# A change to a kernel

A Trainium2 kernel in raw Bass. Each change is traced through the code before it is run; then its result is given, and at the end why.

## The inputs

From the reference program:

~~~python
D_MODEL = 1024
BATCH = 1
SEQ = 512
DEPTH = 1
CHUNK = 64
N_HEADS = 8
HEAD_DIM = 64
D_ATTN = N_HEADS * HEAD_DIM
LEFT_CHUNKS = 8
BAND = (LEFT_CHUNKS + 1) * CHUNK
REL_CLIP = 128
N_REL = 2 * REL_CLIP + 1
D_CONV = D_MODEL // 2
CONV_W = 31
N_BRANCH = 2
D_IN = 2 * D_CONV + 3 * D_ATTN + N_BRANCH * D_MODEL
PEER_HEADS = 8
PEER_NKEYS = 128
PEER_N = PEER_NKEYS * PEER_NKEYS
PEER_DQ = 256
PEER_DH = PEER_DQ // 2
PEER_TOPK = 16
PEER_BLOCK = 128
EPS = 1e-6
NEG_INF = -1e30
kernel_name = 'hybrid_conv_chunkattn_peer_adaln'
_drawn_inputs = setup_inputs
def setup_inputs(seed: int = 0) -> dict:
    key = jax.random.key(seed)
    ks = jax.random.split(key, 24)
    f32 = jnp.float32
    def nrm(k, shape, scale):
        return jax.random.normal(k, shape, f32) * scale
    L, D = DEPTH, D_MODEL
    return {
        'x': nrm(ks[0], (BATCH, SEQ, D), 1.0),
        'c': nrm(ks[1], (BATCH, D), 1.0),
        'w_ada': nrm(ks[2], (L, D, 6 * D), 0.5 * D ** -0.5),
        'b_ada': nrm(ks[3], (L, 6 * D), 0.02),
        'norm1_g': 1.0 + nrm(ks[4], (L, D), 0.1),
        'norm2_g': 1.0 + nrm(ks[5], (L, D), 0.1),
        'w_in': nrm(ks[6], (L, D, D_IN), D ** -0.5),
        'conv_dw': nrm(ks[7], (L, CONV_W, D_CONV), CONV_W ** -0.5),
        'conv_b': nrm(ks[8], (L, D_CONV), 0.02),
        'conv_ln_g': 1.0 + nrm(ks[9], (L, D_CONV), 0.1),
        'conv_ln_b': nrm(ks[10], (L, D_CONV), 0.02),
        'w_conv_out': nrm(ks[11], (L, D_CONV, D), D_CONV ** -0.5),
        'q_norm_g': 1.0 + nrm(ks[12], (L, HEAD_DIM), 0.1),
        'k_norm_g': 1.0 + nrm(ks[13], (L, HEAD_DIM), 0.1),
        'rel_bias': nrm(ks[14], (L, N_HEADS, N_REL), 0.5),
        'w_attn_out': nrm(ks[15], (L, D_ATTN, D), D_ATTN ** -0.5),
        'w_out': nrm(ks[16], (L, D, D), D ** -0.5),
        'peer_wq': nrm(ks[17], (L, D, PEER_HEADS * PEER_DQ), D ** -0.5),
        'peer_keys': nrm(ks[18], (L, PEER_HEADS, 2, PEER_NKEYS, PEER_DH), PEER_DH ** -0.5),
        'peer_u': nrm(ks[19], (L, PEER_N, D), D ** -0.5),
        'peer_v': nrm(ks[20], (L, PEER_N, D), PEER_HEADS ** -0.5),
    }
def setup_inputs(seed=0):
    import zlib
    import numpy as np
    out = dict(_drawn_inputs(seed))
    spreads = {}
    factors = {'b_ada': 4.096,
     'norm1_g': 4.14,
     'norm2_g': 2.697,
     'conv_b': 8.0,
     'conv_ln_g': 4.216,
     'conv_ln_b': 23.077,
     'q_norm_g': 8.0,
     'k_norm_g': 8.0,
     'rel_bias': 4.995}
    for name, (base, spread) in spreads.items():
        noise = np.random.default_rng([zlib.crc32(name.encode()), seed]).standard_normal(out[name].shape)
        drawn = base * np.exp(spread * noise) if base else spread * noise
        out[name] = __import__('jax').numpy.asarray(drawn.astype(out[name].dtype))
    for name, factor in factors.items():
        out[name] = (out[name] * factor).astype(out[name].dtype)
    return out
~~~

## The kernel

This version passes the check below. Parts that the changes do not touch are left out, as marked.

~~~python
from contextlib import ExitStack
import numpy as np
import concourse.bass as bass
from concourse import mybir
ACT = mybir.ActivationFunctionType
ALU = mybir.AluOpType
AX = mybir.AxisListType
F32 = mybir.dt.float32
F32R = mybir.dt.float32r
U32 = mybir.dt.uint32
BF16 = mybir.dt.bfloat16
F16 = mybir.dt.float16
P = 128
T = 512
D = 1024
DC = D // P
# ... lines 17 to 21 left out
TAPS = 31
# ... lines 23 to 25 left out
NKEY = 128
LOWEST = -3.0e38
MASKED = -1e30
RING = 4
# ... lines 30 to 36 left out
GLU0, QK0, V0, MIX0 = 0, 8, 16, 20
GATES_FIRST = 5
MIX = []
# ... lines 40 to 50 left out
TB = 32
# ... lines 52 to 56 left out
ND = T - P
DT = ND // P
GT = DT
# ... lines 60 to 72 left out
G_TURNS = ND // TURN_TOKENS
# ... lines 74 to 95 left out
ADA = 6 * DC
ADA_FIRST = 2 * DC
SH_ROW = 4
QUAD = 4
ADA_ORDER = (8, 4, 9, 10, 5, 11, 6, 12, 7, 13, 14, 15)
assert sorted(ADA_ORDER) == list(range(SH_ROW, ADA_FIRST))
# ... lines 102 to 108 stand in the diff
            return ctx.enter_context(nc.sbuf_tensor("sb_" + name, shape, dt))
        def sem(name):
            return ctx.enter_context(nc.semaphore(name))
        w_hi = sb("w_hi", [P, RING, 1024], F32R)
        w_lo = sb("w_lo", [P, RING, 1024], F32R)
        act_hi = sb("act_hi", [P, DC, T], F32R)
        act_lo = sb("act_lo", [P, DC, T], F32R)
        mix_hi = sb("mix_hi", [P, DC, T], F32R)
        mix_lo = sb("mix_lo", [P, DC, T], F32R)
        stage = sb("stage", [P, RING, 1024])
        x = sb("x", [P, DC, T])
        wide = sb("wide", [P, DC, T])
# ... lines 121 to 123 left out
        htok = sb("htok", [P, D])
# ... lines 125 to 128 left out
        ident = const[:, 0:P]
# ... lines 130 to 144 left out
        y = at(2048, [CC, T])
        U_W = TAPS - 1 + T
# ... lines 147 to 152 left out
        cond2 = at(6272, [1024])
# ... lines 154 to 157 left out
        cond = at(0, [1024])
# ... lines 159 to 206 left out
        acc = at(10240, [1024])
# ... lines 208 to 214 left out
        oend = at(3 * 4 * ND, [DT, 1024])
# ... lines 216 to 228 left out
        bank = [ctx.enter_context(nc.psum_tensor(f"bank{b}", [P, 512], F32)) for b in range(8)]
        SB = bank[0:4]
        SHR, SHC = bank[0], bank[2]
        IDLE = bank[3], bank[0]
        STAT, XB = bank[1], (bank[2], bank[3])
        UB = bank[4:8]
# ... lines 235 to 249 left out
        cond_in = sem("cond_in")
# ... lines 251 to 257 left out
        gw_out = [sem(f"gw_out{i}") for i in range(2)]
        out_in = [sem(f"out_in{i}") for i in range(2)]
        w_round = sem("w_round")
# ... lines 261 to 266 stand in the diff
        sq_ok = sem("sq_ok")
        sa_ok = sem("sa_ok")
        sq_used = sem("sq_used")
# ... lines 270 to 282 left out
        v_sum = sem("v_sum")
# ... lines 284 to 321 left out
        row_in = [sem(f"row_in{i}") for i in range(ROWS)]
        row_used = sem("row_used")
        acc_zero = sem("acc_zero")
# ... lines 325 to 331 stand in the diff
        def sums_read(n):
            if n < QK0:
                return (sig_ok if n % 2 == 0 else u_ok), n // 2 + 1
            if n < V0:
                return sq_ok, DC + n - QK0 + 1
            if n < MIX0:
                return v_ok, n - V0 + 1
            if n < WOUT0:
                kind = MIX[n - MIX0]
                return (m_ok, kind[1] + 1) if kind[0] == "out" else (sig_ok, CC + 2 * kind[1] + kind[2] + 1)
# ... lines 342 to 344 left out
        def _(sp):
            for i in range(2):
                half = slice(i * DC // 2, (i + 1) * DC // 2)
                sp.dma_start(x[:, half, :], x_d[half].rearrange("c p t -> p c t")).then_inc(x_in[i], 16)
            def load(n, slot, src):
                if not isinstance(n, int) or n >= RING:
                    sp.wait_ge(w_split, n - RING + 1)
                return sp.dma_start(stage[:, slot, :], src.rearrange("a p n -> p (a n)"))
            def sh_load(k):
                sp.dma_start(sh_w[:, k, :], w_sh[k]).then_inc(sh_in[k], 16)
            def ada_load(n):
                if n >= 4:
                    sp.wait_ge(ada_used, n - 3)
                sp.dma_start(ada[:, n % 4, :], w_ada[n]).then_inc(ada_in[n % 4], 16)
            def front_load(n):
                load(n, n, w_front[n:n + 1]).then_inc(w_in[n], 16)
            sh_load(0)
            sh_load(1)
            sp.dma_start(const[:, :], const_d).then_inc(par_in, 16)
            sp.dma_start(cond, c_d.to_broadcast([P, D])).then_inc(cond_in, 16)
            for k in range(2, DC):
                sh_load(k)
            sp.dma_start(par[:, :], par_d).then_inc(par_in, 16)
# ... lines 368 to 376 left out
            with sp.Fori(1, FRONT // RING) as turn:
                for slot in range(RING):
                    load(turn * RING + slot, slot, w_front[bass.ds(turn * RING + slot, 1)]).then_inc(w_in[slot], 16)
            with sp.Fori(0, G_FIRST // RING) as turn:
                for slot in range(RING):
                    load(turn * RING + (FRONT + slot), slot, u_d[bass.ds(turn * RING + slot, 1)]).then_inc(w_in[slot], 16)
# ... lines 383 to 386 left out
            for q in range(G_FIRST, EARLY):
                load(FRONT + q, q % RING, u_d[q:q + 1]).then_inc(w_in[q % RING], 16)
# ... lines 389 to 391 left out
            load(FUSED, FUSED % RING, u_d[EARLY:EARLY + 1]).then_inc(w_in[FUSED % RING], 16)
# ... lines 393 to 395 left out
            def old_g(lap, s, first=False):
                tile_free(lap, first)
                sp.dma_start(tiles[s][0], g_d[bass.ds(lap, 1)].rearrange("a p n m -> p (a n m)")).then_inc(old_in[s], 16)
# ... lines 399 to 402 left out
            def old_a(lap, s, first=False):
# ... lines 404 to 406 left out
                sp.dma_start(a_old[s], a_d[bass.ds(lap * LAP, LAP)].rearrange("a p t -> p a t")).then_inc(at_in[s], 16)
            def lap_loads(lap, s, first=False, last=False):
                def unit_load(c, src):
                    slot = (STEP0 + c) % RING
                    load(lap * (3 * LAP) + (STEP0 + c), slot, src).then_inc(w_in[slot], 16)
                for k in range(LAP):
                    unit_load(3 * k, v_d[bass.ds(lap * LAP + k, 1)])
# ... lines 414 to 416 left out
                    if not (last and k == LAP - 1):
                        unit_load(3 * k + 1, u_d[bass.ds(lap * LAP + (EARLY + 1 + k), 1)])
                    if first and k == 0:
                        for i in range(2):
                            sp.wait_ge(gw_out[i], 16 * ND // TB // 2)
# ... lines 422 to 426 left out
                    if k == 1 and last:
                        sp.wait_ge(c_mul, 2 * LAP * (LAPS - 1))
                        sp.wait_ge(x2_out, 16)
                        sp.dma_start(xend, x2_d.rearrange("c p t -> p c t")).then_inc(x2_in, 16)
                    unit_load(3 * k + (1 if last and k == LAP - 1 else 2), v_d[bass.ds(lap * LAP + (EARLY + k), 1)])
# ... lines 432 to 436 left out
            for m in range(DC):
                sp.wait_ge(fin_ok, m + 1)
                sp.dma_start(out_d[m], xend[:, m, :]).then_inc(out_in[m % 2], 16)
            for i in range(2):
# ... lines 441 to 446 stand in the diff
                if h in (2, 3):
                    pool.wait_ge(qkn_ok, DC)
                elif h >= 4:
                    pool.wait_ge(sb_ok, PAIR * (h // 2 - 1))
                pool.dma_start(toeps[h % 4], toep_d[:, h, :]).then_inc(toep_in[h % 2], 16)
# ... lines 452 to 457 stand in the diff
                pool.dma_start(ada2[:, n % 2, :], w_ada[n - SH_ROW]).then_inc(ada2_in[n % 2], 16)
            pool.wait_ge(m_ok, DC)
            pool.dma_start(keys[:, :, :], keys_d).then_inc(keys_in, 16)
            def split_unit(n, slot):
                pool.wait_ge(w_round, n + 1)
                if isinstance(n, int):
                    pool.wait_ge(w_split, n)
                else:
                    pool.nop(nofuse=True)
                nc.gpsimd.tensor_tensor(w_lo[:, slot, :], stage[:, slot, :], w_hi[:, slot, :].bitcast(F32),
                                        ALU.subtract).then_inc(w_split, 1)
# ... lines 469 to 471 left out
            pool.dma_start(x2_d.rearrange("c p t -> p c t"), x[:, :, :]).then_inc(x2_out, 16)
# ... lines 473 to 477 left out
            v_rows_d = v_d.rearrange("j i d -> (j i) d")
            def gather(slot, which, k):
                pool.indirect_dma_start(row(slot), None, v_rows_d if which else u_rows_d,
# ... lines 481 to 487 left out
            for step_ in range(STEPS):
                for which in range(2):
                    for k in range(2):
                        pick = 2 * step_ + k + (0 if which else EARLY_DOTS)
                        if pick < PICKS:
                            if n >= ROWS:
                                pool.wait_ge(row_used, EARLY_DOTS + n - ROWS + 1)
                            elif n == 0:
                                pool.wait_ge(g_ok, ND // 4)
# ... lines 497 to 500 left out
        def round_unit(act, n, slot):
# ... lines 502 to 505 left out
            nc.scalar.activation(w_hi[:, slot, :], stage[:, slot, :], ACT.Copy).then_inc(w_round, 1)
        @block.scalar
        def _(act):
            act.dma_start(cond_col, c_d.rearrange("o (p k) -> (o p) k", k=DC)).then_inc(condc_in, 16)
            act.wait_ge(condc_in, 16)
            nc.scalar.activation(cond_col, cond_col, ACT.Silu).then_inc(condc_ok, 1)
            squares = 0
            def square(src, used):
# ... lines 514 to 516 left out
                nc.scalar.activation(sq[:, squares % 2, :], src, ACT.Square).then_inc(sq_ok, 1)
# ... lines 518 to 526 left out
            act.wait_ge(cond_in, 16)
            nc.scalar.activation(cond, cond, ACT.Silu).then_inc(cond_ok, 1)
            act.wait_ge(ones_ok, 2)
            nc.scalar.activation(small[:, 42:43], ones[:, 0:1], ACT.Sqrt).then_inc(rt_early, 1)
            def token_roots(n):
                act.wait_ge(ms_ok, n)
                nc.scalar.activation(small[:, 32:32 + TT], small[:, 32:32 + TT], ACT.Sqrt, scale=1.0 / D, bias=small[:, 41:42]
# ... lines 534 to 538 left out
            nc.scalar.activation(sh_row, SHR[0:1, 0:SH_ROW * P], ACT.Copy).then_inc(sh_cp, 1)
            round_unit(act, 2, 2)
            hi = 0
            def norm_chunk(m, done, scale, shift):
                nonlocal hi
                act.wait_ge(n_pre, done + m + 1)
                nc.scalar.activation(wide[:, m, :], wide[:, m, :], ACT.Identity, scale=scale, bias=shift
                                     ).then_inc(a_pre, 1)
                act.wait_ge(a_pre, done + m + 1)
                nc.scalar.activation(act_hi[:, m, :], wide[:, m, :], ACT.Copy).then_inc(a_hi, 1)
                hi += 1
            for m in range(DC):
# ... lines 551 to 553 left out
                if m == 0:
                    round_unit(act, QUAD - 1, QUAD - 1)
                    act.dma_start(selt, selt_d).then_inc(selt_in, 16)
            def evac(n):
                pb = UB[n % 4][:, :]
# ... lines 559 to 565 left out
                elif n < V0:
                    nc.scalar.activation(wide[:, n - QK0, :], pb, ACT.Copy).then_inc(qk_ok, 1)
                    square(pb, squares - 1)
            for n in range(V0 + 1):
                if n >= 1:
                    evac(n - 1)
# ... lines 572 to 577 stand in the diff
                else:
                    act.wait_ge(w_used, MIX0)
                nc.scalar.activation(vtok[:, tt, :], UB[tt][:, :], ACT.Copy).then_inc(v_ok, 1)
            for s in range(HEADS * TT + LAG + 1):
# ... lines 582 to 586 left out
                if s in AHEAD:
                    round_unit(act, MIX0 + AHEAD.index(s), (MIX0 + AHEAD.index(s)) % RING)
                r = s - LAG
                if 0 <= r < HEADS * TT:
# ... lines 591 to 595 left out
                    nc.scalar.activation(pt[:, h % 2, 0:q + 1, q * P:(q + 1) * P],
                                         UB[r % 2][:, 0:n].rearrange("p (b q) -> p b q", q=P),
                                         ACT.Copy).then_inc(pt_ok, 1)
                if r in [PAIR * k + BEHIND - 2 for k in range(1, TT)]:
                    pair = r // PAIR - 1
                    act.wait_ge(o_ok, PAIR * (pair + 1))
                    nc.scalar.activation(mix_hi[:, CC + pair, :], UB[2 + pair % 2][:, :], ACT.Copy).then_inc(a_hi, 1)
                    hi += 1
# ... lines 604 to 612 stand in the diff
                    _, m, br = kind
                    act.wait_ge(w_used, n + 1)
                    nc.scalar.activation(gate[:, m, :] if br else wide[:, m, :], UB[n % 4][:, :], ACT.Sigmoid).then_inc(sig_ok, 1)
            for n in range(MIX0, WOUT0):
# ... lines 617 to 619 left out
                if n > MIX0:
# ... lines 621 to 626 left out
                if n == Y_OUT - 2:
                    for i in range(CC):
                        act.wait_ge(y_nrm, i + 1)
                        nc.scalar.activation(y[:, i, :], y[:, i, :], ACT.Silu, scale=col("ln_g", i),
                                             bias=col("ln_b", i)).then_inc(y_act, 1)
                        act.wait_ge(y_act, i + 1)
                        nc.scalar.activation(mix_hi[:, i, :], y[:, i, :], ACT.Copy).then_inc(a_hi, 1)
                        hi += 1
            def merged_round(m):
# ... lines 636 to 639 left out
                nc.scalar.activation(act_hi[:, m, :], wide[:, m, :], ACT.Copy).then_inc(a_hi, 1)
# ... lines 641 to 653 left out
            for m in range(DC):
                norm_chunk(m, DC, small[:, 16 + m:17 + m], mod[:, 3 * DC + m:3 * DC + m + 1])
                if m in (5, DC - 1):
                    half = int(m == DC - 1)
                    act.wait_ge(ht_ok, 4 * half + 4)
                    nc.scalar.activation(htok[:, half * 512:half * 512 + 512], XB[half][:, :], ACT.Copy).then_inc(ht_cp, 1)
            def wq_evac(c):
# ... lines 661 to 664 left out
                nc.scalar.activation(qf[:, c % 2, :], UB[n % 4][:, :], ACT.Copy).then_inc(qf_ok, 1)
            def ks_evac(c):
                act.wait_ge(ks_ok, c + 1)
                nc.scalar.activation(scores[:, :, c, :], XB[c % 2][:, :].rearrange("p (t k) -> p t k", t=TT),
                                     ACT.Copy).then_inc(sc_ok, 1)
# ... lines 670 to 678 left out
            nc.scalar.activation(rank_of.rearrange("p (r c) -> p r c", c=P),
                                 iota16.rearrange("p (r o) -> p r o", o=1).to_broadcast([P, TOPK, P]),
                                 ACT.Copy).then_inc(ro_ok, 1)
            def slab(t, per, b, first=False):
                q = t * per + b
                if not first:
# ... lines 685 to 688 left out
                    nc.scalar.activation(ga[:, k % 2, :], UB[k][:, 0:ND], ACT.Gelu).then_inc(ge_ok, 1)
                turns = t * (per // 4) + (FRONT // RING + 1 + (b + 3) // 4)
                round_unit(act, (q + (FRONT + 3), turns * 16), (b + 3) % RING)
                if not first:
                    act.wait_ge(ge_ok, q)
                    src, dst = ga[:, k % 2, :], a_d[bass.ds(q - 1, 1)].rearrange("a p t -> p (a t)")
                    act.dma_start(dst, src).then_inc(a_out[k % 2], 16)
            def list_copies(tt, pos):
                act.wait_ge(ijt_ok, tt + 1)
                for c in range(3):
                    src = UB[pos][:, c * P:(c + 1) * P]
                    if c < 2:
                        nc.scalar.activation(ijb[:, tt * TURN_BATCHES:(tt + 1) * TURN_BATCHES, c, :],
                                             src.rearrange("p (n t) -> p n t", t=HB), ACT.Copy).then_inc(ijt_cp, 1)
                    else:
                        nc.scalar.activation(wt[:, tt * P:(tt + 1) * P], src, ACT.Copy).then_inc(ijt_cp, 1)
# ... lines 705 to 712 left out
            def g_turn(it, first):
                for b in range(G_UNITS):
# ... lines 715 to 717 left out
                    for j in [2 * n + k for n in share(TURN_BATCHES, b) for k in range(2)]:
# ... lines 719 to 723 left out
                        nc.scalar.activation(gb[:, s, :, o:o + 4], bank[j % 4][:, :].rearrange("p (t j) -> p j t", t=4),
                                             ACT.Copy, scale=1.0 / GATE_UNIT).then_inc(g_cp, 1)
# ... lines 726 to 729 left out
            def c_high(idx, pos, unit):
                act.wait_ge(c_mul, idx + 1)
                act.wait_ge(w_used, unit - 3 * LAP + 1)
                nc.scalar.activation(mix_hi[:, pos % C_RING, 0:ND], cf[:, pos % 2, :], ACT.Copy).then_inc(c_hi, 1)
            def gelu_new(q, par, unit):
                act.wait_ge(w_used, unit + 1)
                nc.scalar.activation(ga[:, par, :], bank[6 + par][:, 0:ND], ACT.Gelu).then_inc(ge_ok, 1)
# ... lines 737 to 772 left out
            for lap in range(DOT_LAPS, LAPS):
                lap_ops(lap // 2, lap % 2, dots=False, last=(lap == LAPS - 1))
            for half in range(2):
# ... lines 776 to 782 stand in the diff
            def link(ins):
                count["step"] += 1
                ins.then_inc(step, 1)
# ... lines 786 to 790 left out
            def split_unit(n, slot):
                dve.wait_ge(w_round, n + 1)
                nc.vector.tensor_tensor(w_lo[:, slot, :], stage[:, slot, :], w_hi[:, slot, :].bitcast(F32),
                                        ALU.subtract).then_inc(w_split, 1)
            lo = 0
            def lo_part(dst, src, hi_ap):
                nonlocal lo
                dve.wait_ge(a_hi, lo + 1)
                nc.vector.tensor_tensor(dst, src, hi_ap.bitcast(F32), ALU.subtract).then_inc(a_lo, 1)
                lo += 1
            def ada_unit(n, src, by, arrived, value):
                dve.wait_ge(arrived, value)
                nc.vector.tensor_tensor_reduce(src, src, by, 1.0, 0.0, ALU.mult, ALU.add,
# ... lines 804 to 810 stand in the diff
            def ada_first(c):
                n = ADA_ORDER.index(c)
                ada_unit(c, ada[:, n % 4, :], cond, ada_in[n % 4], 16 * (n // 4 + 1))
# ... lines 814 to 830 left out
            def token_inverse(k):
# ... lines 832 to 837 left out
                for tt in range(TT):
                    nc.vector.tensor_scalar(rstd[:, tt * P:(tt + 1) * P], ident, small[:, 36 + tt:37 + tt], None, ALU.mult
# ... lines 840 to 853 left out
            dve.wait_ge(cond_ok, 1)
# ... lines 855 to 863 left out
            for m in range(DC):
# ... lines 865 to 868 left out
                lo_part(act_lo[:, m, :], wide[:, m, :], act_hi[:, m, :])
# ... lines 870 to 874 left out
            def conv(first, n):
                for k in range(first, min(first + n, CC * TAPS)):
                    pair, k2 = divmod(k, 2 * TAPS)
                    w, i = k2 // 2, 2 * pair + k2 % 2
                    src, wt = u[:, i, w:w + T], col("dw", i * TAPS + w)
                    if w == 0:
                        dve.wait_ge(u_ok, i + 1)
                        dve.wait_ge(msk_ok, 1)
                        ins = nc.vector.tensor_scalar(y[:, i, :], src, wt, col("conv_b", i), ALU.mult, ALU.add)
                    else:
                        dve.wait_ge(tap_ok, k - 1)
                        ins = nc.vector.scalar_tensor_tensor(out=y[:, i, :], in0=src, scalar=wt, in1=y[:, i, :],
                                                             op0=ALU.mult, op1=ALU.add)
                    ins.then_inc(tap_ok, 1)
                return first + n
            done = 0
            for n in range(MIX0):
                if QUAD - 2 <= n <= V0:
                    split_unit(n + 2, (n + 2) % RING)
                if n == V0:
                    split_unit(n + 3, (n + 3) % RING)
                j = n - 1
                if 0 <= j < QK0 and j % 2 == 1:
                    i = j // 2
                    dve.wait_ge(w_used, j + 1)
                    dve.wait_ge(sig_ok, i + 1)
# ... lines 901 to 907 stand in the diff
                                            ).then_inc(ms_ok, 1)
                    dve.wait_ge(rt_ok, 2)
                    nc.vector.reciprocal(rstd[0:16, :], rstd[0:16, :]).then_inc(ms_ok, 1)
                if n > V0:
                    for m in range((n - V0 - 1) * 3, min((n - V0) * 3, 8)):
                        dve.wait_ge(rb_ok, m + 1)
                        dve.wait_ge(qk_ok, m + 1)
                        nc.vector.scalar_tensor_tensor(out=wide[:, m, :], in0=wide[:, m, :],
# ... lines 916 to 924 stand in the diff
                nc.vector.tensor_tensor(mix_lo[:, CC + pair, :], UB[2 + pair % 2][:, :],
                                        mix_hi[:, CC + pair, :].bitcast(F32), ALU.subtract).then_inc(a_lo, 1)
                lo += 1
            for s in range(HEADS * TT + 4):
# ... lines 929 to 933 left out
                if s < HEADS * TT:
# ... lines 935 to 940 left out
                    link(nc.vector.tensor_tensor_reduce(sc(s), SB[s % 4][:, 0:n],
                                                        toeps[h % 4][:, T - n:T], 1.0, LOWEST, ALU.add, ALU.max,
# ... lines 943 to 951 left out
            def merge(m):
                n = MIX0 + MIX.index(("out", m))
                dve.wait_ge(w_used, n + 1)
                dve.wait_ge(sig_ok, CC + 2 * m + 2)
                a = mark(nc.vector.tensor_tensor(wide[:, m, :], wide[:, m, :], UB[n % 4][:, :], ALU.mult))
                b = mark(nc.vector.tensor_tensor(gate[:, m, :], gate[:, m, :], XB[m % 2][:, :], ALU.mult))
                dve.wait_ge(step, b)
# ... lines 959 to 964 stand in the diff
                done = conv(done, 6)
            dve.wait_ge(tap_ok, CC * TAPS)
            nc.vector.memset(small[:, 60:61], 0.0).then_inc(conv_ok, 1)
# ... lines 968 to 982 left out
            for n in range(Y_OUT, WOUT0):
# ... lines 984 to 986 left out
                if MIX[n - 1 - MIX0][0] == "out":
                    merge(MIX[n - 1 - MIX0][1])
# ... lines 989 to 991 left out
            assert ada_at == ADA_FIRST + WOUT0 - MIX0 and Y_SQ + 3 < Y_OUT
            for m in range(DC - 1):
                lo_part(act_lo[:, m, :], wide[:, m, :], act_hi[:, m, :])
            merge(DC - 1)
            lo_part(act_lo[:, DC - 1, :], wide[:, DC - 1, :], act_hi[:, DC - 1, :])
            n1 = ADA_FIRST + WOUT0 - MIX0
# ... lines 998 to 1145 left out
            dve.wait_ge(w_split, POOL_LAST)
# ... lines 1147 to 1160 left out
            def hot_batch(it, n, first):
# ... lines 1162 to 1166 left out
                nc.vector.tensor_tensor(hot_ij[s].rearrange("p c a i b -> p (c a) i b"), iota2.to_broadcast([P, HB, P, 2]),
                                        numbers.to_broadcast([P, HB, P, 2]), ALU.is_equal).then_inc(i2_ok, 1)
# ... lines 1169 to 1190 left out
            def c_low(idx, pos):
                dve.wait_ge(c_hi, idx + 1)
                nc.vector.tensor_tensor(mix_lo[:, pos % C_RING, 0:ND], cf[:, pos % 2, :],
                                        mix_hi[:, pos % C_RING, 0:ND].bitcast(F32), ALU.subtract).then_inc(c_lo, 1)
# ... lines 1195 to 1221 left out
            nc.vector.memset(acc, 0.0).then_inc(acc_zero, 1)
# ... lines 1223 to 1272 left out
                lap_ops(j, 1)
                lap_ops(j, 2)
            for lap in range(DOT_LAPS, LAPS):
# ... lines 1276 to 1282 stand in the diff
                    dve.wait_ge(t3_ok, m + 1)
                    nc.vector.scalar_tensor_tensor(out=xend[:, m, :], in0=bank[(m + 6) % 8][:, :],
                                                   scalar=mod[:, 5 * DC + m:5 * DC + m + 1], in1=xend[:, m, :],
                                                   op0=ALU.mult, op1=ALU.add).then_inc(fin_ok, 1)
        @block.tensor
        def _(pe):
# ... lines 1289 to 1295 left out
            def product(out, slot, dcs, rhs_hi, rhs_lo, col0=0, squares={}):
                for i, dc in enumerate(dcs):
                    for k in squares.get(i, ()):
                        sum_squares(k, CC)
                    w = slice(col0 + dc * P, col0 + (dc + 1) * P)
                    nc.tensor.matmul(out, w_hi[:, slot, w], rhs_hi[:, dc, :], start=(i == 0), stop=False)
                    nc.tensor.matmul(out, w_hi[:, slot, w], rhs_lo[:, dc, :], start=False, stop=False)
                    last = nc.tensor.matmul(out, w_lo[:, slot, w], rhs_hi[:, dc, :], start=False,
                                            stop=(i == len(dcs) - 1))
                return last
            def unit(n, squares={}):
                pe.wait_ge(w_split, n + 1)
                if n >= 4:
                    pe.wait_ge(*sums_read(n - 4))
                product(UB[n % 4][:, :], n % RING, range(DC), act_hi, act_lo, squares=squares).then_inc(w_used, 1)
            def chunk(n, width, dc, first_lo):
                pe.wait_ge(a_lo, first_lo + dc + 1)
                w = slice(dc * P, (dc + 1) * P)
                for j in range(n, n + width):
                    if dc == 0:
                        pe.wait_ge(w_split, j + 1)
                        if j >= 4:
                            pe.wait_ge(*sums_read(j - 4))
                    out = UB[j % 4][:, :]
                    nc.tensor.matmul(out, w_hi[:, j % RING, w], act_hi[:, dc, :], start=(dc == 0), stop=False)
# ... lines 1321 to 1347 left out
            def keep_warm(n, k):
                src = mix_hi[:, 0, :] if k else x[:, 0, :]
                for _ in range(n):
                    nc.tensor.matmul(IDLE[k][:, :], mix_hi[:, 0, 0:P] if k else ident, src, start=True, stop=True)
# ... lines 1352 to 1366 left out
            for dc in range(DC):
                chunk(0, QUAD, dc, 0)
            for n in range(QUAD, V0):
                unit(n)
                if n > QK0:
                    sum_squares(n - 1 - QK0, DC, sel[:, n - 1 - QK0, :], STAT[0:16, :])
# ... lines 1373 to 1379 stand in the diff
                if m >= 2:
# ... lines 1381 to 1390 stand in the diff
                    nc.tensor.matmul(UB[tt][:, :], act_hi[:, dc, t], w_lo[:, :, w], start=False, stop=False)
                    last = nc.tensor.matmul(UB[tt][:, :], act_lo[:, dc, t], w_hi[:, :, w], start=False,
                                            stop=(dc == DC - 1))
                    if tt >= 1 and dc % 3 == 1 and spreads < DC:
                        spread(spreads)
                        spreads += 1
                if tt < TT - 1:
                    last.then_inc(v_sum, 1)
# ... lines 1399 to 1412 left out
            def turned(r):
# ... lines 1414 to 1418 left out
                for b in range(att(r)[1] + 1):
                    last = nc.tensor.transpose(UB[r % 2][:, b * P:(b + 1) * P], sc(r)[:, b * P:(b + 1) * P], ident)
                last.then_inc(t_ok, 1)
            def outputs(r):
# ... lines 1423 to 1426 left out
                t = slice(q * P, (q + 1) * P)
# ... lines 1428 to 1443 left out
            def mix_unit(n):
                kind = MIX[n - MIX0]
# ... lines 1446 to 1451 left out
                pe.wait_ge(w_split, n + 1)
# ... lines 1453 to 1489 left out
            for m in range(DC + 2):
                if m < DC:
                    pe.wait_ge(a_pre, DC + m + 1)
                    nc.tensor.transpose(XB[m // 4][:, m % 4 * P:(m % 4 + 1) * P], wide[:, m, GT * P:(GT + 1) * P],
                                        ident).then_inc(ht_ok, 1)
# ... lines 1495 to 1503 left out
            def slab(t, per, b):
                q = t * per + b
                pe.wait_ge(w_split, q + (FRONT + 1))
# ... lines 1507 to 1514 left out
            def lists(tt, q):
# ... lines 1516 to 1521 left out
                nc.tensor.transpose(UB[(q + 2) % 4][:, 2 * P:3 * P], ijw[tt % 2][:, 2, :], ident).then_inc(ijt_ok, 1)
# ... lines 1523 to 1532 left out
            def g_turn(it, first):
                for b in range(G_UNITS):
                    if b == LIST_UNIT + 2 and it + 1 < DT:
                        pe.wait_ge(ijt_cp, 3 * it + 6)
                    slab(it, G_UNITS, G_FIRST + b)
                    if b == LIST_UNIT and it + 1 < DT:
                        lists(it + 1, it * G_UNITS + G_FIRST + b)
                    for t in [n * HB + k for n in share(TURN_BATCHES, b) for k in range(HB)]:
# ... lines 1541 to 1545 left out
                        for m in range(PARTS):
                            last = nc.tensor.matmul(bank[j % 4][:, (t % 4) * P:(t % 4 + 1) * P],
# ... lines 1548 to 1556 left out
            def new_slab(n, slot, par, gelus):
                pe.wait_ge(w_split, n + 1)
                pe.wait_ge(ge_ok, gelus)
                product(bank[6 + par][:, 0:ND], slot, range(DC), act_hi[:, :, 0:ND], act_lo[:, :, 0:ND]).then_inc(w_used, 1)
            def v_half(slot, c, half, first=False, final=False):
                w = slice(half * 512, half * 512 + 512)
                for tt in range(DT):
                    out, t = bank[half * DT + tt][:, :], slice(tt * P, (tt + 1) * P)
                    nc.tensor.matmul(out, mix_hi[:, c, t], w_hi[:, slot, w], start=first, stop=False)
                    nc.tensor.matmul(out, mix_hi[:, c, t], w_lo[:, slot, w], start=False, stop=False)
                    last = nc.tensor.matmul(out, mix_lo[:, c, t], w_hi[:, slot, w], start=False, stop=final)
                    if final:
                        last.then_inc(o_sum, 1)
                return last
            def v_slab(n, slot, idx, c, first=False):
                pe.wait_ge(w_split, n + 1)
# ... lines 1573 to 1583 stand in the diff
                v_half(slots[0], c, 0)
                pe.wait_ge(w_split, n + 2)
# ... lines 1586 to 1598 stand in the diff
            def lap_ops(j, off, first=False, last=False):
                lap = j * 2 + off
                for k in range(LAP):
# ... lines 1602 to 1614 left out
def layouts(i):
# ... lines 1616 to 1619 left out
    def cols(v):
        return np.asarray(v).reshape(-1, P).T
# ... lines 1622 to 1628 left out
    for kind in MIX:
        order.append(w_in[20 + DC * kind[2] + kind[1]] if kind[0] == "gate" else w_mix[kind[1]])
    order += list(units(w["w_out"][0])) + list(units(w["peer_wq"][0]))
    w_ada = w["w_ada"][0].T.reshape(ADA, P, D)
# ... lines 1633 to 1648 left out
    rel = np.clip(np.arange(P)[:, None] - np.arange(T)[None, :] + 384, -128, 128) + 128
    toep = w["rel_bias"][0][:, rel].transpose(1, 0, 2)
    keys = w["peer_keys"][0].reshape(2 * PH, NKEY, P).transpose(2, 0, 1)
    u = w["peer_u"][0].reshape(NKEY, NKEY, DC, P).transpose(1, 3, 2, 0).reshape(NKEY, P, D)
    v = w["peer_v"][0].reshape(NKEY, NKEY, D).transpose(1, 0, 2)
    return {
        "w_front": f(np.stack(order)), "w_sh": f(w["w_ada"][0][:, :SH_ROW * P].reshape(P, DC, SH_ROW * P).transpose(1, 0, 2)),
        "w_ada": f(w_ada[list(ADA_ORDER) + list(range(ADA_FIRST, ADA))]), "c": f(w["c"]), "par": f(par), "const": const,
        "selt": selt, "x": f(w["x"][0].T.reshape(DC, P, T)), "toep": f(toep), "keys": f(keys), "u": f(u), "v": f(v),
        "u_rows": f(w["peer_u"][0]),
    }
def kernel(**inputs):
# ... lines 1661 to 1663 left out
    nc = bacc.Bacc("TRN2", target_bir_lowering=False, num_devices=1)
    aps = [nc.dram_tensor(f"{k}_dram", a.shape, F32, kind="ExternalInput").ap() for k, a in arrays.items()]
    g_d = nc.dram_tensor("g_scratch", (NKEY // 4, P, ND // TB, 4 * TB), F32, kind="Internal").ap()
# ... lines 1667 to 1672 stand in the diff
~~~

## The check

Each version is built for the chip and then run in the instruction-level simulator with its race detector on. The run must end, and the outputs must be finite and agree with the reference within bounds. A version can fail by a data race, a semaphore race, a deadlock, NaN or inf, wrong values, a read of memory that it has not written, or a refusal by the build. The simulator fills memory that was never written with NaN and refuses most reads of bytes that still belong to an earlier tile. The race detector takes semaphore waits and drains, with what follows from them, as order. Queue order serves between TensorE's matmuls and transposes, except in the row-tile case below; on another engine it does not order a compute instruction's write after an earlier compute instruction's read, whatever the distance. It also counts as data races, when nothing orders them, two engines on one PSUM bank and 32-partition quadrant, reads included; two matmuls from different row tiles of one tiling mode into one bank and quadrant; and two Pool instructions in which different Q7 cores both read or both write the same 16 partitions, the cores being counted from each operand's start partition. A wait on an engine's compute instruction covers its earlier compute instructions. Most reads of SBUF or PSUM bytes last written under another tensor's name are refused, padding included.

## Change 1, to the kernel above

~~~diff
--- before.py
+++ after.py
@@ -102,7 +102,7 @@
 def att(s):
     pair, r = divmod(s, PAIR)
     return 2 * pair + r % 2, r // 2
-def block_program(nc, w_front, w_sh, w_ada, c_d, par_d, const_d, selt_d, x_d, toep_d, keys_d, u_d, v_d, u_rows_d, g_d, a_d, x2_d, out_d):
+def block_program(nc, w_front, w_sh, w_ada, c_d, par_d, const_d, selt_d, x_d, toep_d, keys_d, u_d, v_d, u_rows_d, g_d, a_d, x2_d, cond_d, out_d):
     ctx = ExitStack()
     with ctx:
         def sb(name, shape, dt=F32):
@@ -261,6 +261,8 @@
         w_split = sem("w_split")
         w_used = sem("w_used")
         cond_ok = sem("cond_ok")
+        cond_out = sem("cond_out")
+        cond2_in = sem("cond2_in")
         ada_used = sem("ada_used")
         mod_ok = sem("mod_ok")
         n_pre = sem("n_pre")
@@ -325,7 +327,7 @@
         w8_ok = sem("w8_ok")
         g8_ok = sem("g8_ok")
         o_sum = sem("o_sum")
-        o_cp = [sem(f"o_cp{i}") for i in range(2)]
+        o_cp = [sem(f"o_cp{i}") for i in range(DT)]
         i2_ok = sem("i2_ok")
         t3_ok = sem("t3_ok")
         fin_ok = sem("fin_ok")
@@ -441,6 +443,8 @@
                 sp.wait_ge(out_in[i], 16 * DC // 2)
         @block.gpsimd
         def _(pool):
+            pool.wait_ge(cond_ok, 1)
+            pool.dma_start(cond_d, cond[0:1, :]).then_inc(cond_out, 16)
             pool.wait_ge(sh_cp, 1)
             nc.gpsimd.memset(u[:, :, 0:TAPS - 1], 0.0).then_inc(msk_ok, 1)
             for h in range(HEADS):
@@ -452,6 +456,8 @@
                 pool.wait_ge(toep_in[h % 2], 16 * (h // 2 + 1))
                 nc.gpsimd.memset(toeps[h % 4][0:CHUNK, T - CHUNK:T], MASKED).then_inc(msk_ok, 1)
             pool.wait_ge(o_ok, HEADS * TT)
+            pool.wait_ge(cond_out, 16)
+            pool.dma_start(cond2, cond_d.to_broadcast([P, D])).then_inc(cond2_in, 16)
             for n in range(ADA_FIRST, ADA):
                 if n >= ADA_FIRST + 2:
                     pool.wait_ge(ada_used, n - 1 - SH_ROW)
@@ -572,6 +578,7 @@
                     round_unit(act, n + 3, (n + 3) % RING)
             act.wait_ge(ms_ok, 2)
             nc.scalar.activation(rstd[0:16, :], rstd[0:16, :], ACT.Sqrt).then_inc(rt_ok, 1)
+            act.wait_ge(cond_out, 16)
             for tt in range(TT):
                 if tt < TT - 1:
                     act.wait_ge(v_sum, tt + 1)
@@ -604,9 +611,6 @@
             act.wait_ge(o_ok, HEADS * TT)
             nc.scalar.activation(mix_hi[:, CC + 3, :], UB[3][:, :], ACT.Copy).then_inc(a_hi, 1)
             hi += 1
-            act.dma_start(cond2, c_d.to_broadcast([P, D])).then_inc(cond_in, 16)
-            act.wait_ge(cond_in, 32)
-            nc.scalar.activation(cond2, cond2, ACT.Silu).then_inc(cond_ok, 1)
             def mix_evac(n):
                 kind = MIX[n - MIX0]
                 if kind[0] == "gate":
@@ -776,7 +780,7 @@
                 for tt in (0, 2):
                     act.wait_ge(o_sum, half * DT + tt + 1)
                     nc.scalar.activation(oend[:, tt, half * 512:half * 512 + 512], bank[half * DT + tt][:, :],
-                                         ACT.Copy).then_inc(o_cp[half], 1)
+                                         ACT.Copy).then_inc(o_cp[tt], 1)
         @block.vector
         def _(dve):
             count = {"step": 0}
@@ -804,7 +808,7 @@
                                                mod[:, n:n + 1]).then_inc(ada_used, 1)
             def ada_rest(n):
                 if n == ADA_FIRST:
-                    dve.wait_ge(cond_ok, 2)
+                    dve.wait_ge(cond2_in, 16)
                 ada_unit(n, ada2[:, n % 2, :], cond2, ada2_in[n % 2], 16 * ((n - ADA_FIRST) // 2 + 1))
             nc.vector.memset(ones, 1.0).then_inc(ones_ok, 1)
             nc.vector.memset(small[:, 41:42], EPS).then_inc(ones_ok, 1)
@@ -901,7 +905,7 @@
                     nc.vector.tensor_tensor(u[:, i, TAPS - 1:], tmp[:, i % 2, :], UB[j % 4][:, :],
                                             ALU.mult).then_inc(u_ok, 1)
                 if n == V0:
-                    done = conv(done, 8)
+                    done = conv(done, 4)
                     dve.wait_ge(sq_used, 2 * DC)
                     count["ms"] += 1
                     nc.vector.tensor_scalar(rstd[0:16, :], STAT[0:16, :], 1.0 / HD, EPS, ALU.mult, ALU.add
@@ -916,9 +920,9 @@
                                                        scalar=small[:, 40:41] if m < 4 else col("kg"),
                                                        in1=XB[m % 2][:, :], op0=ALU.mult, op1=ALU.mult
                                                        ).then_inc(qkn_ok, 1)
-                        done = conv(done, 2)
+                        done = conv(done, (4, 3, 2, 3, 3, 2, 3, 2)[m])
                 if 4 <= n <= V0:
-                    done = conv(done, 6 if n < V0 else 5)
+                    done = conv(done, 6 if n < V0 else 3)
             def o_lo(pair):
                 nonlocal lo
                 dve.wait_ge(a_hi, lo + 1)
@@ -959,6 +963,7 @@
                 nc.vector.tensor_tensor(wide[:, m, :], wide[:, m, :], gate[:, m, :], ALU.add).then_inc(m_ok, 1)
             for n in range(MIX0, MIX0 + len(AHEAD)):
                 split_unit(n, n % RING)
+            done = conv(done, 4)
             o_lo(3)
             for n in range(MIX0, Y_SUM):
                 split_unit(n + 3, (n + 3) % RING)
@@ -1276,7 +1281,7 @@
                 lap_ops(lap // 2, lap % 2, dots=False, last=(lap == LAPS - 1))
             for half in range(2):
                 dve.wait_ge(o_sum, half * DT + 2)
-                nc.vector.tensor_copy(oend[:, 1, half * 512:half * 512 + 512], bank[half * DT + 1][:, :]).then_inc(o_cp[half], 1)
+                nc.vector.tensor_copy(oend[:, 1, half * 512:half * 512 + 512], bank[half * DT + 1][:, :]).then_inc(o_cp[1], 1)
                 if half == 0:
                     dve.wait_ge(x2_in, 16)
                 for m in range(half * DC // 2, (half + 1) * DC // 2):
@@ -1373,7 +1378,7 @@
             sum_squares(DC - 1, DC, sel[:, DC - 1, :], STAT[0:16, :])
             pe.wait_ge(selt_in, 16)
             pe.wait_ge(par_in, 32)
-            pe.wait_ge(w_split, MIX0)
+            pe.wait_ge(w_split, MIX0 - 1)
             def spread(m):
                 if m == 0:
                     pe.wait_ge(ms_ok, 3)
@@ -1381,10 +1386,23 @@
                     pe.wait_ge(qkn_ok, m - 1)
                 nc.tensor.matmul(XB[m % 2][:, :], selt[:, m * P:(m + 1) * P], rstd[0:16, :],
                                  start=True, stop=True).then_inc(rb_ok, 1)
+            def v_part(tt, s):
+                t, out = slice(tt * P, (tt + 1) * P), UB[tt][:, s.start * P:s.stop * P]
+                for dc in range(DC):
+                    w = slice(dc * P, (dc + 1) * P)
+                    nc.tensor.matmul(out, act_hi[:, dc, t], w_hi[:, s, w], start=(dc == 0), stop=False)
+                    nc.tensor.matmul(out, act_hi[:, dc, t], w_lo[:, s, w], start=False, stop=False)
+                    last = nc.tensor.matmul(out, act_lo[:, dc, t], w_hi[:, s, w], start=False, stop=(dc == DC - 1))
+                return last
             spreads = 0
             for tt in range(TT):
                 pe.wait_ge(*sums_read(V0 - 4 + tt))
                 t = slice(tt * P, (tt + 1) * P)
+                if tt == 0:
+                    v_part(tt, slice(0, RING - 1))
+                    pe.wait_ge(w_split, MIX0)
+                    v_part(tt, slice(RING - 1, RING)).then_inc(v_sum, 1)
+                    continue
                 for dc in range(DC):
                     w = slice(dc * P, (dc + 1) * P)
                     nc.tensor.matmul(UB[tt][:, :], act_hi[:, dc, t], w_hi[:, :, w], start=(dc == 0), stop=False)
@@ -1573,11 +1591,13 @@
                 pe.wait_ge(c_lo, idx + 1)
                 v_half(slot, c, 0, first)
                 v_half(slot, c, 1, first).then_inc(w_used, 1)
+            def turned_tile(m, tt):
+                src = oend[:, tt, m * P:(m + 1) * P] if tt < DT else acc[:, m * P:(m + 1) * P]
+                return nc.tensor.transpose(bank[(m + 6) % 8][:, tt * P:(tt + 1) * P], src, ident)
             def turned_out(m):
-                out = bank[(m + 6) % 8]
                 for tt in range(DT):
-                    nc.tensor.transpose(out[:, tt * P:(tt + 1) * P], oend[:, tt, m * P:(m + 1) * P], ident)
-                nc.tensor.transpose(out[:, ND:T], acc[:, m * P:(m + 1) * P], ident).then_inc(t3_ok, 1)
+                    turned_tile(m, tt)
+                turned_tile(m, GT).then_inc(t3_ok, 1)
             def last_slabs(n, slots, idx, c):
                 pe.wait_ge(w_split, n + 1)
                 pe.wait_ge(c_lo, idx + 1)
@@ -1586,13 +1606,22 @@
                 pe.wait_ge(c_lo, idx + 2)
                 v_half(slots[1], c + 1, 0, final=True)
                 v_half(slots[0], c, 1)
-                pe.wait_ge(o_cp[0], DT)
+                for tt in range(DT):
+                    pe.wait_ge(o_cp[tt], 1)
                 pe.wait_ge(row_used, 2 * PICKS)
                 for m in range(DC // 2):
                     turned_out(m)
                 v_half(slots[1], c + 1, 1, final=True)
-                pe.wait_ge(o_cp[1], DT)
-                for m in range(DC // 2, DC):
+                early = (DC // 2, DC // 2 + 1)
+                for tt in (GT, 0, 1):
+                    if tt < DT:
+                        pe.wait_ge(o_cp[tt], 2)
+                    for m in early:
+                        turned_tile(m, tt)
+                pe.wait_ge(o_cp[2], 2)
+                for m in early:
+                    turned_tile(m, 2).then_inc(t3_ok, 1)
+                for m in range(DC // 2 + 2, DC):
                     turned_out(m)
             new_slab(FUSED, FUSED % RING, 0, EARLY - 1)
             pe.wait_ge(g_cp, ND // 4)
@@ -1667,6 +1696,7 @@
     a_d = nc.dram_tensor("a_scratch", (EARLY, P, ND), F32, kind="Internal").ap()
     x2_d = nc.dram_tensor("x2_scratch", (DC, P, T), F32, kind="Internal").ap()
     out_d = nc.dram_tensor("out_dram", (DC, P, T), F32, kind="ExternalOutput").ap()
-    block_program(nc, *aps, g_d, a_d, x2_d, out_d)
+    cond_d = nc.dram_tensor("cond_scratch", (1, D), F32, kind="Internal").ap()
+    block_program(nc, *aps, g_d, a_d, x2_d, cond_d, out_d)
     r = run_bass_kernel_spmd(nc, [{f"{k}_dram": a for k, a in arrays.items()}], core_ids=[0])
     return np.ascontiguousarray(r.results[0]["out_dram"].reshape(1, D, T).transpose(0, 2, 1))
~~~

### Trace

1. The hunks, in order.
- `block_program` takes `cond_d`; the last hunk creates it as Internal DRAM `(1, D)` and passes it before `out_d`.
- New semaphores `cond_out`, `cond2_in`; `o_cp` grows from 2 to `DT` = (512-128)/128 = 3.
- Pool start: waits `cond_ok` ≥ 1, stores `cond[0:1, :]` to `cond_d`.
- Pool after `o_ok`: waits `cond_out`, loads `cond2` by broadcast, `cond2_in` +16.
- Scalar: `cond_out` wait before the vtok copies; the load and Silu of `cond2` removed.
- Scalar and vector output copies increment `o_cp[tt]`.
- Vector: `ada_rest` waits `cond2_in`; conv counts redistributed.
- Tensor: `w_split` wait lowered to `MIX0 - 1`; `v_part` for tt = 0; `turned_tile`, and a reordered tail in `last_slabs`.

2. The `cond_d` argument. Signature order `..., a_d, x2_d, cond_d, out_d`, call order `*aps, g_d, a_d, x2_d, cond_d, out_d`. They match. `cond_d` is (1, 1024), and `cond[0:1, :]` is [1,1024] fp32: equal shapes. `cond_d.to_broadcast([P, D])` has the form of `c_d.to_broadcast([P, D])`, where `c` is (1, D). Legal, no cast.

3. Store of `cond`. `cond = at(0, [1024])`; the Silu in place increments `cond_ok` to 1, and Pool waits for 1. `cond_ok` now has a single increment, so the value 1 is unambiguous. The other reader, `dve.wait_ge(cond_ok, 1)`, only reads. Does anything overwrite bytes 0..4095 of that region before the DMA has read it? The added `act.wait_ge(cond_out, 16)` stands before the `vtok` copies, which suggests vtok lies over `cond`; its declaration is left out. Other overlays, `u` or `tmp` for instance, are also left out. The Pool memset of `u[:, :, 0:TAPS-1]` follows the DMA on the same queue without waiting for its completion; if `u` covered `cond` it would already collide with the vector reads of `cond` in `ada_first`, which run in the front units while `u` is written. `y` at 2048 is in the same units as `cond2` at 6272 and `acc` at 10240; with [1024] fp32 as 4096 bytes, `y` = [CC, T] = 4*512*4 = 8192 bytes, spanning 2048..10240 if `at` counts bytes. That would put `cond2` inside `y`, so the units should be settled.

4. Units of `at`. `oend = at(3 * 4 * ND, [DT, 1024])`: 4*ND = 1536. `acc` at 10240 would be overlapped by `oend` from 4608 to 4608+3072 = 7680 in elements, or to 16896 in bytes. `acc` and `oend` are both live in the final transposes, so bytes would overlap: elements are the unit. In elements, `y` is 2048..4096, `cond` 0..1024, `cond2` 6272..7296. `U_W` = 542, so `u` takes 4*542 = 2168, and from 4096 would end at 6264, just below 6272. `vtok` = TT*512 = 2048 fits 0..2048, consistent with the wait placed before it. `cond` and `y` are disjoint, so conv writes do not touch `cond`.

5. The wait on `cond_out` by scalar and Pool. One DMA, one increment of 16, two waiters at 16; nothing clears it. No semaphore race. Deadlock? Pool issues the store after `cond_ok`, which scalar gives after `cond_in` (16) early in its program; neither depends on Pool. Pool's delayed start puts the `u` memset and toep loads after `cond_ok`, and those came after `sh_cp`, which scalar issues after `cond_ok` in its program. No cycle.

6. `cond_in` now has only the sync load of 16; the scalar's second +16 and its wait for 32 are gone together. `act.wait_ge(cond_in, 16)` stays. Does another reader of `cond_ok` ≥ 2 remain? The only printed one was in `ada_rest`, changed. The activation table was Silu there; removing it costs nothing, since `y` Silu later gets its table from placement.

7. Load of `cond2`. Formerly on scalar after `act.wait_ge(o_ok, HEADS*TT)`, followed by the `mix_hi[:, CC+3, :]` copy. Now on Pool after `pool.wait_ge(o_ok, HEADS * TT)`. What occupies 6272..7296 beforehand? Attention tiles, in left-out lines. With `o_ok` at 32, all attention products have completed, with them the pt reads. Scalar's pt copies feed products, hence ordered through `pt_ok` into `o_ok`. Vector's score and softmax work feeds the transposes and so `o_ok`. Does the new issuer lose order that scalar's queue alone supplied? The race detector does not treat scalar queue order as ordering a write after an earlier read, and this DMA is ordered after the attention accesses here by waits in any case; the chain through `o_ok` holds for both, except that scalar may have waited on further semaphores. Those of its printed waits before that point are upstream of `o_ok`, such as `o_ok` itself, `v_sum`, `ms_ok`.

8. Does the removed scalar wait on `cond_in` 32 gate anything else? Scalar no longer waits for the DMA before the gates; mix_evac writes `wide`, `gate`, not cond2. `gate`'s allocation is left out; its sigmoid write waits `w_used` n+1, after tensor's mix work. Later users of 6272..7296, such as `oend` (4608..7680), come far later, behind all `ada_rest` reads on vector and `ada_used` waits.

9. `ada_rest`: `if n == ADA_FIRST: dve.wait_ge(cond2_in, 16)`. First n is `ADA_FIRST` = 16, before the first read of `cond2`. Content: DRAM holds silu(c) in full after `cond_out` 16. The DRAM read after write is ordered by `pool.wait_ge(cond_out, 16)`. Values equal the former ones. Pool then issues `ada2` loads; vector's first `ada_rest` waits for both. `o_ok` 32 does not need `ada_rest`. No cycle.

10. Conv total. It must reach CC*TAPS = 124. Calls in the n loop: for n in 4..V0 = 4..16: n = 4..15 gives 12*6 = 72, n = 16 now 4 + 3 = 7. Sum 79. n = 17..19: m ranges 0-2, 3-5, 6-7; counts 4+3+2+3+3+2+3+2 = 22. Sum 101. Then 4 after AHEAD split: 105. Then `conv(done, 6)` in `for n in range(MIX0, Y_SUM)`. Before: 72+8+5+16 = 101, the same 101 before the mix. So the added 4 goes on top and conv is capped by `min`. Total stays guarded: `dve.wait_ge(tap_ok, CC * TAPS)` needs all 124; `Y_SUM - MIX0` trips of 6 sufficed from 101, so 105 suffices too.

11. Order in conv: tap k (w ≥ 1) waits `tap_ok` ≥ k-1, meaning taps up to k-2 are done, and pairs alternate i. Independent of where calls split. `w == 0` needs `u_ok` i+1: k = 0,1 at n = 4 with `u_ok` 2, produced at n = 2 and 4 (j = 1, 3); the product for n = 4 comes before. Pair 1 starts at k = 62: n = 14, after all four. `y` bytes 2048..4096: the moved four taps touch the same `y`, `u` during the AHEAD window; does anything overwrite `u` or `y` earlier? `cond2` at 6272 lies above `u`. Conv continued through later n before, so `u` and `y` were live there anyway.

12. Tensor `w_split` wait. `MIX0 - 1` = 19 means units 0..18 split, so slots 0, 1, 2 (units 16, 17, 18). `v_part(0, slice(0, 3))` reads `w_hi[:, 0:3, w]` as rhs, [P, 3, 128] = 384 columns, into `UB[0][:, 0:384]`. Then `w_split` 20, `v_part(0, slice(3, 4))` into columns 384:512, rhs [P,1,128] into [P,128], consistent with the full form where `w_hi[:, :, w]` went to a 2-D [P,512]. Unit order: `split_unit(n+2)` at n = 16 gives 18, then `split_unit(19)`. Matches; Pool's splits start later.

13. PSUM bits. Part one starts with dc = 0 start, clearing the whole bank's bits over 128 partitions and overwriting 0:384. Part two's start clears the bits of the bank again, including columns 0:384, but that group is complete and never added to; data stays. The Trainium skill's PSUM page says only the bits are cleared. Right values. `first_mm` overwrites 384:512. Sum written, `v_sum` 1 on the last matmul, and completion in order covers the first part.

14. `continue` for tt = 0 skips spreads, which need tt ≥ 1; and `last.then_inc(v_sum)` for tt < 3 is replaced. `v_sum` counts: tt 0, 1, 2, as scalar's `v_sum` tt+1 expects. tt = 1..3 then read all slots after 20. Deadlock: does `w_split` 20 depend on v work? `split_unit(19)` at vector n = 16 precedes `conv` and `ms`; w_round for 19 comes from scalar before `ms_ok`. Fine. Variable `t` used in v_part is local.

15. Scalar's `cond_out` wait precedes v evacuation; for tt = 3 waits `w_used` MIX0. Store finishes long before.

16. `o_cp`. Scalar: half 0 increments o_cp[0], o_cp[2]; half 1 again. Vector: o_cp[1] each half. Each reaches 2, one engine per semaphore; a semaphore per producer. Tensor waits 1 on each in half 0, equal to the old 3. Half 1 waits 2 before reading half-1 columns.

17. Tail banks. half 0 sums in banks 0-2, half 1 in banks 3-5. m = 0..3 go to banks 6, 7, 0, 1. Before them o_cp all ≥ 1: banks 0-2 evacuated. Early m = 4, 5 go to banks 2, 3: (10)%8 = 2, 11%8 = 3. Bank 3 holds half-1 sum for tt = 0, `v_half` with `bank[half*DT+tt]` = bank 3.

18. Order there: `for tt in (GT, 0, 1)`. GT = DT = 3, so the first pass has no wait and does `turned_tile(4, 3)` into bank 2 and `turned_tile(5, 3)` into bank 3, columns 384:512. Bank 3 at that time carries the final half-1 sums for tt = 0, which scalar reads after `o_sum` ≥ 4: `act.wait_ge(o_sum, half*DT + tt + 1)`, `bank[half * DT + tt][:, :]` all 512 columns. Nothing holds the tensor write to bank 3 until `o_cp[0]` ≥ 2, which is waited only in the next pass. The transpose is queued right after the last `v_half`, whose tt = 0 group finished earlier. So does the write also destroy data? It overwrites columns 384:512 of the unevacuated tile, from all 128 partitions.

19. Is any other wait closing it? Between `v_half(slots[1], c+1, 1, final=True)` and the first transpose no wait is printed; hunks show these lines adjacent. Earlier `o_cp` waits cover half 0 only. Formerly `pe.wait_ge(o_cp[1], DT)` held this. Bank 2 for m = 4 was read in half 0, o_cp[2] ≥ 1: safe. Bank 3 is open. The [P, 512] fp32 allocation of each `bank` confirms bank 3 is one physical bank.

20. Later tiles: m = 6, 7 in banks 4, 5 come after o_cp[1], o_cp[2] ≥ 2. `t3_ok` increments: 4 for half 0, then m = 4, 5, then 6, 7; order kept. `acc` read after `row_used`. No trouble there.

21. Forecast: the sole fault is the tensor transpose of (m = 5, tt = 3) into bank 3 unordered against the scalar copy of bank 3. The race detector reports it on any timing; wrong values would be second.

Verdict before the run: it fails with a data race (chance of passing: 4 in 100).

### Result

The version failed with a data race.

~~~text
PsumBankConflict: PSUM bank conflict (core 0): Activation READ(bank3) and the earlier PE WRITE(bank3) both use PSUM bank 3, partitions 0-31, and nothing orders them: the earlier instruction is PE instruction #8213 and engine Activation is only synchronized with PE instructions through #8205.
Prior Instruction I-13104 :  PE Matmult out=[dt.float32@bank3_set+384:[[512, 128], [1, 128]]] in=[dt.float32@sb_const_set:[[640, 128], [1, 128]], dt.float32@sb_scr_set+10880:[[13952, 128], [1, 128]]] start_tensor_calc=True stop_tensor_calc=True is_transpose=True tile_size=(128, 128) tile_position=(0, 0) 
Current Instruction I-3726 : ACT Activation wait:S[o_sum]>=4 out=[dt.float32@sb_scr_set+5120:[[13952, 128], [1, 512]]] in=[dt.float32@bank3_set:[[512, 128], [1, 512]], 0, 1, 0] func=ActivationFunctionType.Copy  update:S[o_cp0]++1
~~~

## Trying a fix

Step 18 found this: I-13104 is `turned_tile(5, GT)` writing bank 3 at +384 from `acc` (10240 + 640); I-3726 is Activation's half-1 copy behind `o_sum` 4. The repair can put `o_cp[0]` ≥ 2 before it; moving tile 0 first does so with an existing wait.

~~~diff
--- before.py
+++ after.py
@@ -1614,5 +1614,5 @@
                 v_half(slots[1], c + 1, 1, final=True)
                 early = (DC // 2, DC // 2 + 1)
-                for tt in (GT, 0, 1):
+                for tt in (0, GT, 1):
                     if tt < DT:
                         pe.wait_ge(o_cp[tt], 2)
~~~

The first pass now waits for `o_cp[0]` 2, so every write to bank 3 follows Activation's copy; bank 2 was already free. The `GT` pass still precedes the waits on `o_cp[1]` and `o_cp[2]`. Each bank still receives four tiles, the tt = 2 transposes stay last and carry `t3_ok`, and no copy waits on these transposes, so no cycle appears. The remaining risk is a later fault that the stopped run hid, and little of the program follows. Chance of passing: 93 in 100.

The patched version passed the check.

The run confirms that one reordered tuple cures the race under the check; the patched version was not run on a chip. The forecast's "every write to bank 3 follows Activation's copy" holds only of the transposes: the `v_half` sums that the copy reads come before it. Given up is the transpose of m = 4, tt = `GT` during that copy, though bank 2 was free; a wait before m = 5 alone would keep it.

## Why change 1 failed

The deciding rule is the check's: two engines on one PSUM bank and quadrant need order, reads included. The removed `pe.wait_ge(o_cp[1], DT)`, which counted all three half-1 copies, used to hold these lines.

A chip has no such order either. The Trainium skill's PSUM page says that a TensorE write overlapping a ScalarE read raises `PSUM_COLLISION` and mostly gives wrong read data. A transpose landing before the copy would replace columns 384 to 511 of the sum. How often the timing hits is not run.

The trace in hindsight. Steps 17 to 19 decided it, and they hold: bank 3 for m = 5, no wait in the `GT` pass, the old `o_cp[1]` wait gone. A detail is false. Step 11 calls the span 2048..4096 of `y` bytes, where step 4 had settled on elements; the forecast does not rest on it.

The patched version differs from the failing one only in the tail order. Its pass therefore settles for the check the doubts of steps 3, 4, 7 and 8 about overlays of `cond`, `cond2`, `vtok` and `gate`, which rested on left-out lines. Step 21's second outcome, wrong values, is not run.

To carry over. When one wait on a whole set of evacuation copies is split per tile and the work is reordered, check for each early PSUM write that the copy of that very bank and quadrant is ordered before it, by its own wait or by one that covers it, even where the write's own input needs no wait.
